# A change to a kernel

A Trainium2 kernel in raw Bass. Each change is traced through the code before it is run; then its result is given, and at the end why.

## The inputs

From the reference program:

~~~python
D_MODEL = 1024
BATCH = 1
SEQ = 512
DEPTH = 2
GDN_HEADS = D_MODEL // 256
GDN_DK = 128
GDN_DV = 128
GDN_QK_W = GDN_HEADS * GDN_DK
GDN_W = GDN_HEADS * GDN_DV
CONV_K = 4
CHUNK = 64
DIFF_HEADS = D_MODEL // 256
DIFF_D = 64
DIFF_W = DIFF_HEADS * 2 * DIFF_D
Q_BLOCK = 128
MIX_W = GDN_W + DIFF_W
D_FF = ((8 * D_MODEL // 3 + 127) // 128) * 128
ROPE_THETA = 10000.0
EPS = 1e-6
IN_SPLITS = (2 * GDN_QK_W + GDN_W,
             GDN_W,
             GDN_HEADS,
             GDN_HEADS,
             DIFF_W,
             DIFF_W,
             DIFF_W)
N_IN = sum(IN_SPLITS)
kernel_name = 'hybrid_gdn_diffattn_macaron'
_drawn_inputs = setup_inputs
def setup_inputs(seed: int = 0) -> dict:
    key = jax.random.key(seed)
    ks = iter(jax.random.split(key, 32))
    L = DEPTH
    conv_c = 2 * GDN_QK_W + GDN_W
    def nrm(k, shape, s):
        return jax.random.normal(k, shape, jnp.float32) * s
    def gain(k, shape):
        return 1.0 + 0.02 * jax.random.normal(k, shape, jnp.float32)
    dt = jnp.exp(jax.random.uniform(next(ks), (L, GDN_HEADS), jnp.float32,
                                    minval=math.log(1e-3), maxval=math.log(1e-1)))
    a_init = jax.random.uniform(next(ks), (L, GDN_HEADS), jnp.float32, minval=1.0, maxval=16.0)
    return {
        'x': nrm(next(ks), (BATCH, SEQ, D_MODEL), 1.0),
        'ffn1_norm': gain(next(ks), (L, D_MODEL)),
        'ffn1_w_gate': nrm(next(ks), (L, D_MODEL, D_FF), D_MODEL ** -0.5),
        'ffn1_w_up': nrm(next(ks), (L, D_MODEL, D_FF), D_MODEL ** -0.5),
        'ffn1_w_down': nrm(next(ks), (L, D_FF, D_MODEL), D_FF ** -0.5),
        'mix_norm': gain(next(ks), (L, D_MODEL)),
        'w_in': nrm(next(ks), (L, D_MODEL, N_IN), D_MODEL ** -0.5),
        'conv_w': nrm(next(ks), (L, CONV_K, conv_c), CONV_K ** -0.5),
        'a_log': jnp.log(a_init),
        'dt_bias': dt + jnp.log(-jnp.expm1(-dt)),
        'gdn_norm': gain(next(ks), (L, GDN_DV)),
        'lambda_q1': nrm(next(ks), (L, DIFF_D), 0.1),
        'lambda_k1': nrm(next(ks), (L, DIFF_D), 0.1),
        'lambda_q2': nrm(next(ks), (L, DIFF_D), 0.1),
        'lambda_k2': nrm(next(ks), (L, DIFF_D), 0.1),
        'diff_norm': gain(next(ks), (L, 2 * DIFF_D)),
        'w_out': nrm(next(ks), (L, MIX_W, D_MODEL), MIX_W ** -0.5),
        'ffn2_norm': gain(next(ks), (L, D_MODEL)),
        'ffn2_w_gate': nrm(next(ks), (L, D_MODEL, D_FF), D_MODEL ** -0.5),
        'ffn2_w_up': nrm(next(ks), (L, D_MODEL, D_FF), D_MODEL ** -0.5),
        'ffn2_w_down': nrm(next(ks), (L, D_FF, D_MODEL), D_FF ** -0.5),
        'final_norm': gain(next(ks), (D_MODEL,)),
    }
def setup_inputs(seed=0):
    import zlib
    import numpy as np
    out = dict(_drawn_inputs(seed))
    spreads = {}
    factors = {'ffn1_norm': 4.02,
     'gdn_norm': 22.509,
     'diff_norm': 19.321,
     'ffn2_norm': 5.942,
     'final_norm': 7.504,
     'lambda_q1': 3.331}
    for name, (base, spread) in spreads.items():
        noise = np.random.default_rng([zlib.crc32(name.encode()), seed]).standard_normal(out[name].shape)
        drawn = base * np.exp(spread * noise) if base else spread * noise
        out[name] = jnp.asarray(drawn.astype(out[name].dtype))
    for name, factor in factors.items():
        out[name] = (out[name] * factor).astype(out[name].dtype)
    return out
~~~

## The kernel

This version passes the check below. Parts that the changes do not touch are left out, as marked.

~~~python
import math
from contextlib import ExitStack
import numpy as np
import concourse.bass as bass
from concourse import mybir
F32 = mybir.dt.float32
F32R = mybir.dt.float32r
ACT = mybir.ActivationFunctionType
ALU = mybir.AluOpType
AX = mybir.AxisListType
P = 128
D = 1024
S = 512
DEPTH = 2
DFF = ((8 * D // 3 + 127) // 128) * 128
H = 4
DV = 128
CH = 64
DD = 64
EPS = 1e-6
KD = D // P
KF = DFF // P
NT = S // P
NCH = S // CH
COL_Q, COL_GATE = 0, 3 * H * P
COL_AB = COL_GATE + H * P
COL_DQ = COL_AB + 2 * H
COL_DV = COL_DQ + 2 * H * P
CONV_K = 4
UP_PAIRS = KF
DOWN_PAIRS = KF // 2
PROJ_PAIRS = 14
OUT_PAIRS = KD // 2
PAIR_UP = [0, UP_PAIRS + DOWN_PAIRS + PROJ_PAIRS + OUT_PAIRS]
PAIR_DOWN = [PAIR_UP[0] + UP_PAIRS, PAIR_UP[1] + UP_PAIRS]
PAIR_PROJ = PAIR_DOWN[0] + DOWN_PAIRS
PAIR_OUT = PAIR_PROJ + PROJ_PAIRS
PAIRS = PAIR_DOWN[1] + DOWN_PAIRS
ROW_CONV, ROW_G1, ROW_GM, ROW_G2, ROW_GDN, ROW_DIFF, ROW_FINAL = 0, 48, 56, 64, 72, 73, 74
ROWS = 82
CONV_OF = {0: 4, 1: 5, 2: 6, 3: 7, 4: 0, 5: 1, 6: 2, 7: 3, 12: 8, 13: 9, 14: 10, 15: 11}
ROPE_OF = {8: 0, 9: 1, 10: 2, 11: 3, 16: 4, 17: 5, 18: 6, 19: 7}
PROJ_COLS = [2 * P * c for c in (2, 3, 0, 1)] + [COL_DQ, COL_DQ + 2 * P, 8 * P, 10 * P] + \
            [COL_DQ + 2 * P * c for c in (2, 3, 4, 5)] + [COL_GATE, COL_GATE + 2 * P]
V_PAIR, GATE_PAIR = 10, 12
CONV_ORDER = {u: i for i, u in enumerate(CONV_OF)}
ROPE_ORDER = {u: i for i, u in enumerate(ROPE_OF)}
L2_BANKS = [4, 5, 7, 6]
SUM_BANK = 6
LN_EXP = "natural_log_exp_and_others"
CONSTS = ["ones", "ident", "tri", "suffix", "rot", "causal"] + [f"level{i}" for i in range(6)]
def shape_constants():
# ... lines 53 to 71 left out
        c[f"level{lv}"] = (i[:, None] // (2 * b) == i[None, :] // (2 * b)) & (i[:, None] % (2 * b) >= b) & (i[None, :] % (2 * b) < b)
    masks = np.stack([np.asarray(c[n], np.float32) for n in CONSTS], 1)
    inv = (1.0 / (np.float32(10000.0) ** (np.arange(0, DD, 2, dtype=np.float32) / np.float32(DD)))).astype(np.float32)
    ang = (np.arange(S, dtype=np.float32)[:, None] * inv[None, :]).astype(np.float32)
    angle = np.stack([np.tile(np.cos(ang).T, (4, 1)), np.tile(np.sin(ang).T, (4, 1))], 1).astype(np.float32)
    init = [0.8 - 0.6 * math.exp(-0.3 * layer) for layer in range(DEPTH)]
    lam = np.tile(np.array([[v, 1.0 - v] for v in init], np.float32)[:, None, :], (1, P, 1))
    return masks, angle, lam
SCAN_STEPS = [0, 0] + [1] * 16
def item_of(i):
    return i % H, NT - 1 - i // H
def mixer_steps():
    steps = [("first",), ("absplit",), ("conv", 0), ("conv", 1),
             ("proj", 2, 0), ("proj", 2, 1), ("ab",),
             ("proj", 3, 0), ("l2sum", 0), ("proj", 3, 1), ("abturn",),
             ("proj", 4, 0), ("l2sum", 1), ("proj", 4, 1),
             ("proj", 5, 0), ("l2sum", 2), ("proj", 5, 1), ("softplus",),
             ("proj", 6, 0), ("l2sum", 3), ("l2norm", 0), ("proj", 6, 1), ("logdecay",),
             ("proj", 7, 0), ("l2sum", 4), ("proj", 7, 1), ("decay",),
             ("proj", 8, 0), ("l2sum", 5), ("proj", 8, 1), ("decayed",),
             ("proj", 9, 0), ("l2sum", 6), ("proj", 9, 1), ("rope", 8),
             ("proj", 10, 0), ("l2sum", 7), ("proj", 10, 1), ("rope", 9), ("l2norm", 1)]
    solve = []
    for g in range(2):
        solve += [("prep", g), ("prepqk", g), ("level0", g)]
        for lv in range(1, 6):
            solve += [("right", g, lv), ("left", g, lv)]
        solve += [("turnkv", g), ("solved", g)]
    fill = [("proj", u, half) for u in range(11, 2 * PROJ_PAIRS) for half in range(2)]
    while fill or solve:
        if solve:
            steps.append(solve.pop(0))
        if fill:
            f = fill.pop(0)
            if f[2] == 0 and f[1] - 1 in ROPE_OF:
                steps.append(("rope", f[1] - 1))
            steps.append(f)
    scan = [(kind, j) for j in range(NCH) for kind in ("scan", "update")]
    ready, squared, summed, norms = [], [], [], []
    i = 0
    while i < H * NT + 3 or scan or ready or squared or summed:
        if i < H * NT + 3:
            steps.append(("attend", i))
            if i >= 3 and (i - 3) % H == H - 1:
                ready.append(("attention", NT - 1 - (i - 3) // H))
        for _ in range(SCAN_STEPS[i] if i < len(SCAN_STEPS) else 1):
            if scan:
                steps.append(scan.pop(0))
                if steps[-1][0] == "update" and steps[-1][1] % 2:
                    ready.append(("delta", steps[-1][1] // 2))
        for o in summed[:]:
            steps.append(("normed", o))
            summed.remove(o)
        for o in squared[:]:
            steps.append(("normsum", o))
            squared.remove(o)
            summed.append(o)
        if ready:
            norms.append(ready.pop(0))
            steps.append(("normsq", len(norms) - 1))
            squared.append(len(norms) - 1)
        i += 1
    return steps, norms
def build(nc, x_in, ffn1_w_gate, ffn1_w_up, ffn1_w_down, w_in, w_out, ffn2_w_gate, ffn2_w_up, ffn2_w_down,
          params_in, a_log, dt_bias, lambda_q1, lambda_k1, lambda_q2, lambda_k2, masks_in, angle_in, lam_in, out):
    ctx = ExitStack()
    with ctx:
        top = [16512]
        def at(name, cols, dt=F32, where=None):
            n = math.prod(cols)
            place = top[0] if where is None else where[0]
            t = nc.alloc_sbuf_tensor_at(name, [P] + list(cols), dt, offset=place)
            size = -(-n * 4 // 32) * 32
            if where is None:
                top[0] += size
            else:
                where[0] += size
            return t
        def sem(name):
            s = ctx.enter_context(nc.semaphore(name))
            layer_sems.append(s)
            return s
# ... lines 154 to 161 left out
        acc = at("acc", [S])
        sq = at("sq", [S])
# ... lines 164 to 173 left out
        qkv = at("qkv", [3 * H, S], F32, w)
        wT = at("wT", [NT, H, P], F32, w)
        qkT = at("qkT", [NT, H, P], F32, w)
        dqk = at("dqk", [2 * H, S], F32, w)
        V = at("V", [NT, H * P], F32, w)
        gate_at = w[0]
        gate = at("gate", [H, S], F32, w)
        state_at = w[0]
        state = at("state", [H, P], F32, w)
        vnew = at("vnew", [H, P], F32, w)
        solve = [w[0]]
        bM = [at(f"bM{s}", [H, P], F32, w) for s in range(2)]
        bB = [at(f"bB{s}", [H, P], F32, w) for s in range(2)]
        bT = [at(f"bT{s}", [H, P], F32, w) for s in range(2)]
        bU = [at(f"bU{s}", [H, P], F32, w) for s in range(2)]
        mixer_end = w[0]
        early = [gate_at]
        xin = at("xin", [S + CONV_K], F32, early)
        yconv = [at(f"yconv{s}", [S], F32, early) for s in range(2)]
        assert early[0] <= state_at
        early = [solve[0]]
        abw = at("abw", [KD, 2 * H], F32, early)
        abh = at("abh", [KD, 2 * H], F32R, early)
        abl = at("abl", [KD, 2 * H], F32R, early)
        abf = at("abf", [S], F32, early)
        solve = [top[0] + (mixer_end - 8 * S * 4 - top[0])]
# ... lines 200 to 223 left out
        def mask(name):
            return masks[:, CONSTS.index(name) - 1, :]
        def over_heads(ap):
            return ap.unsqueeze(1).broadcast_to([P, H, P])
        def over_cols(ap):
            return ap.unsqueeze(2).broadcast_to([P, H, P])
        psum = ctx.enter_context(nc.psum_tensor("psum", [P, 8, S], F32))
        ps = [psum[:, i] for i in range(8)]
        def heads(bank):
            return ps[bank][:].rearrange("p (h c) -> p h c", h=H)
        xtok = hh[:, 0:8, :].bitcast(F32)
        s_in = [ctx.enter_context(nc.semaphore(f"x_loaded{t}")) for t in range(NT)]
        s_const = ctx.enter_context(nc.semaphore("const_loaded"))
        s_turn = ctx.enter_context(nc.semaphore("turned"))
        s_kept = ctx.enter_context(nc.semaphore("turned_kept"))
        s_memset = ctx.enter_context(nc.semaphore("memset_done"))
# ... lines 240 to 243 left out
            def _(sp):
                sp.dma_start(ident0[:], masks_in[:, CONSTS.index("ident"), :]).then_inc(s_const, 16)
                sp.dma_start(ones[:], masks_in[:, CONSTS.index("ones"), :]).then_inc(s_const, 16)
                sp.dma_start(masks[:], masks_in[:, 1:, :]).then_inc(s_const, 16)
                sp.dma_start(angle[:], angle_in).then_inc(s_const, 16)
                for t in range(NT):
                    sp.dma_start(xstage[:, t, :], x_in[t * P:(t + 1) * P, :]).then_inc(s_in[t], 16)
            @block.tensor
            def _(pe):
                pe.wait_ge(s_const, 64)
                for t in range(NT):
                    pe.wait_ge(s_in[t], 16)
                    for q in range(2):
                        for j in range(4):
                            last = pe.transpose(ps[2 * t + q][:, j * P:(j + 1) * P],
                                                xstage[:, t, (4 * q + j) * P:(4 * q + j + 1) * P], ident0[:])
                        last.then_inc(s_turn, 1)
            @block.vector
            def _(dve):
                dve.memset(eps_c[:, 0:1], EPS).then_inc(s_memset, 1)
                dve.memset(eps_c[:, 1:2], -0.5 * math.log(P)).then_inc(s_memset, 1)
                for t in range(NT):
                    for q in range(2):
                        dve.wait_ge(s_turn, 2 * t + q + 1)
                        dve.tensor_copy(x[:, 4 * q:4 * q + 4, t * P:(t + 1) * P],
                                        ps[2 * t + q][:].rearrange("p (j c) -> p j c", j=4)).then_inc(s_kept, 1)
# ... lines 270 to 294 left out
        conv_done, silu_done, gate_done = sem("conv_done"), sem("silu_done"), sem("gate_done")
        rope_mm, rope_sin, rope_cos, rope_done = sem("rope_mm"), sem("rope_sin"), sem("rope_cos"), sem("rope_done")
        l2_sq, l2_mm, l2_r, l2_done = sem("l2_sq"), sem("l2_mm"), sem("l2_r"), sem("l2_done")
# ... lines 298 to 302 left out
        b_done, r_mm, r_done, du_mm, tu_done = (sem("b_done"), sem("r_mm"), sem("r_done"), sem("du_mm"),
                                                sem("tu_done"))
# ... lines 305 to 314 left out
        steps, norms = mixer_steps()
# ... lines 316 to 318 left out
        MIX_PARTS = 1 + 2 + 1 + 4
        def normed(o):
            kind, t = norms[o]
            tok = slice(t * P, (t + 1) * P)
            src, first = (qkv, 0) if kind == "delta" else (dqk, H)
            return (kind, t, src[:, 0:H, tok], xh[:, first:first + H, tok], xl[:, first:first + H, tok],
                    6 if o < 2 * NT - 1 else 4, (sq, acc)[o % 2])
        def norms_before(j):
            return sum(st[0] == "normsum" for st in steps[:steps.index(("update", j))])
        def updates_before(o):
            return sum(st[0] == "update" for st in steps[:steps.index(("normsum", o))])
        def flat(ap):
            return ap.rearrange("p h c -> p (h c)")
        def wait_half(engine, u):
            if u % 2 == 0:
                engine.wait_ge(half_done, u // 2 + 1)
            else:
                engine.wait_ge(pair_done, 2 + PAIR_PROJ + u // 2 + 1)
        def body(l):
            with nc.Block() as block:
                @block.sync
                def _(sp):
                    sp.dma_start(par[:], params_in[l]).then_inc(par_in, 16)
                    def load(n, slot, parts):
                        sp.wait_ge(lo_done, n + 1)
                        for dst, src in parts:
                            sp.dma_start(dst, src).then_inc(raw_in[slot], 16)
                    def load_up(f, i, slot):
                        mats = (ffn1_w_gate, ffn1_w_up) if f == 0 else (ffn2_w_gate, ffn2_w_up)
                        load(i + PAIR_UP[f], slot, [
                            (raw[:, slot, KD * a:KD * a + KD, :],
                             m[l].rearrange("(k p) (n c) -> n p k c", p=P, c=P)[i]) for a, m in enumerate(mats)])
                    def load_rows(n, slot, m, j):
                        rows_of = m[l].rearrange("(j k p) n -> j k p n", k=2, p=P)[j]
                        load(n, slot, [
                            (raw[:, slot, KD * a:KD * a + KD, :].rearrange("p m c -> p (m c)"), rows_of[a])
                            for a in range(2)])
                    def load_cols(n, slot, mat, col):
                        src = mat[l].rearrange("(k p) n -> p k n", p=P)
                        dst = raw[:, slot, :, :].rearrange("p (k a) c -> p k (a c)", a=2)
                        load(n, slot, [(dst[:, 4 * a:4 * a + 4, :], src[:, 4 * a:4 * a + 4, col:col + 2 * P])
                                       for a in range(2)])
                    def ffn(f):
                        down = ffn1_w_down if f == 0 else ffn2_w_down
                        with sp.Fori(0, UP_PAIRS // 2) as it:
                            for u in range(2):
                                load_up(f, it * 2 + u, (PAIR_UP[f] + u) % 2)
                        with sp.Fori(0, DOWN_PAIRS // 2) as it:
                            for u in range(2):
                                load_rows(it * 2 + u + PAIR_DOWN[f], (PAIR_DOWN[f] + u) % 2, down, it * 2 + u)
                        last = PAIR_DOWN[f] + DOWN_PAIRS - 1
                        load_rows(last, last % 2, down, DOWN_PAIRS - 1)
                    ffn(0)
                    for p in range(PROJ_PAIRS):
                        load_cols(PAIR_PROJ + p, (PAIR_PROJ + p) % 2, w_in, PROJ_COLS[p])
                        if p == 1:
                            sp.wait_ge(pair_done, 2 + PAIR_PROJ)
                            sp.dma_start(abw[:], w_in[l].rearrange("(k p) n -> p k n", p=P)[:, :, COL_AB:COL_AB + 2 * H])\
                              .then_inc(mix_in, 16)
# ... lines 378 to 386 left out
                def _(act):
                    def chained(counter=[0]):
                        counter[0] += 1
                        act.wait_ge(act_chain, counter[0])
                    def split(n, slot, k):
                        act.wait_ge(raw_in[slot], (k + 1) * 32)
                        act.wait_ge(pair_done, n + 1)
                        act.activation(wh[:, slot], raw[:, slot], ACT.Copy).then_inc(hi_done, 1)
                    def split_static(n):
                        if n < PAIRS:
                            split(n, n % 2, n // 2)
                    def heads_of_x(s, gain_row):
                        for m in range(KD):
# ... lines 400 to 407 left out
                            elif s and m == 0:
                                act.wait_ge(norm_mm, s)
                            act.activation((sq, rstd)[m % 2][:], x[:, m], ACT.Square).then_inc(sq_done, 1)
                        act.preload_act_table(ACT.Ln)
                    def norm_factor(s):
                        act.wait_ge(norm_mm, s + 1)
                        act.activation(sq[:], ps[7][:], ACT.Ln, scale=1.0 / D, bias=eps_c[:, 0:1]).then_inc(ln_done, 1)
                        act.wait_ge(ln_done, s + 1)
                        act.activation(rstd[:], sq[:], ACT.Exp, scale=-0.5).then_inc(rstd_done, 1)
                    def up_step(f, i):
                        q = i + UP_PAIRS * f
                        act.wait_ge(tg_done, q + 1)
                        act.activation(tg[:], tg[:], ACT.Silu).then_inc(sg_done, 1)
                        act.wait_ge(h_new, q + 1)
                        at_i = hh[:, i] if isinstance(i, int) else hh[:, bass.ds(i, 1)].rearrange("p a c -> p (a c)")
                        act.activation(at_i, tu[:], ACT.Copy).then_inc(hh_done, 1)
                    def ffn(f):
                        norm_factor(2 * f)
                        for i in range(2):
                            up_step(f, i)
                            split_static(PAIR_UP[f] + i + 2)
                        with act.Fori(1, UP_PAIRS // 2) as it:
                            for u in range(2):
                                n = PAIR_UP[f] + u + 2
                                up_step(f, it * 2 + u)
                                split(it * 2 + n, n % 2, it + n // 2)
                        for j in range(DOWN_PAIRS - 1):
                            split_static(PAIR_DOWN[f] + j + 2)
                    act.wait_ge(par_in, 16)
                    split_static(0)
                    heads_of_x(0, ROW_G1)
                    split_static(1)
                    ffn(0)
                    heads_of_x(1, ROW_GM)
                    split_static(PAIR_PROJ + 1)
                    def act_step(kind, *a):
                        if kind == "first":
                            norm_factor(1)
                        elif kind == "conv" or kind == "proj" and a[1] == 1:
                            u = a[0]
                            if u in CONV_OF:
                                c, n = CONV_OF[u], CONV_ORDER[u]
                                act.wait_ge(conv_done, n + 1)
                                act.activation(qkv[:, c], yconv[n % 2][:], ACT.Silu).then_inc(silu_done, 1)
                                if n < 2 * H:
                                    if n == 0:
                                        act.wait_ge(rstd_done, 2)
                                    elif n == 1:
                                        act.wait_ge(norm_mm, 2)
                                    else:
                                        act.wait_ge(l2_mm, n - 1)
                                    act.wait_ge(silu_done, n + 1)
                                    act.activation((sq, acc)[n % 2][:], qkv[:, c], ACT.Square).then_inc(l2_sq, 1)
                            elif u // 2 in (V_PAIR, V_PAIR + 1):
                                j, p = u % 2, u // 2 - V_PAIR
                                wait_half(act, u)
                                for b in range(2):
                                    i = act.activation(V[:, 2 * j + b, p * 256:(p + 1) * 256],
                                                       ps[u % 4][:, b * 256:(b + 1) * 256], ACT.Copy,
                                                       scale=rtok[:, 2 * j + b:2 * j + b + 1])
                                i.then_inc(v_evac, 1)
                            elif u // 2 >= GATE_PAIR:
                                c = u - 2 * GATE_PAIR
                                act.wait_ge(mix_evac, 20 + c + 1)
                                act.activation(gate[:, c], gate[:, c], ACT.Silu).then_inc(gate_done, 1)
                            if u % 2:
                                split_static(PAIR_PROJ + u // 2 + 2)
                        elif kind == "absplit":
                            act.wait_ge(mix_in, 16 * MIX_PARTS)
                            act.activation(abh[:], abw[:], ACT.Copy).then_inc(ab_hi, 1)
                        elif kind == "softplus":
                            act.wait_ge(lam_prod, 2)
                            act.activation(lsum[:], lsum[:], ACT.Exp).then_inc(lam_exp, 1)
                            act.activation(hpar[:, 0, :], hpar[:, 0, :], ACT.Exp).then_inc(spe_exp, 1)
                            act.wait_ge(spe_in, 1)
                            act.activation(gt[:], gt[:], ACT.Exp, scale=-1.0).then_inc(act_chain, 1)
                            act.activation(beta[:], ab[:, :, H:2 * H], ACT.Exp, scale=-1.0).then_inc(spe_exp, 1)
                            chained()
                            act.activation(gt[:], gt[:], ACT.Ln, bias=1.0).then_inc(spe_ln, 1)
                        elif kind == "decayed":
                            act.preload_act_table_set(LN_EXP)
                            act.wait_ge(gcol_mm, 1)
                            act.activation(ecol[:], ps[SUM_BANK][:, 128:128 + NT * H].rearrange("p (t h) -> p t h", h=H),
                                           ACT.Exp).then_inc(gcol_exp, 1)
# ... lines 492 to 495 left out
                        elif kind == "l2norm":
                            act.preload_act_table_set(LN_EXP)
                            for n in range(4 * a[0], 4 * a[0] + 4):
                                bank = L2_BANKS[n % 4]
                                act.wait_ge(l2_mm, n + 1)
                                act.activation(ps[bank][:], ps[bank][:], ACT.Ln, bias=eps_c[:, 0:1]).then_inc(act_chain, 1)
                            for n in range(4 * a[0], 4 * a[0] + 4):
# ... lines 503 to 551 left out
                        elif kind == "attend":
                            i, = a
                            if i == 0:
                                act.preload_act_table_set(LN_EXP)
                            q = i - 2
                            if 0 <= q < H * NT:
                                n = (item_of(q)[1] + 1) * P
                                if q >= 2:
                                    act.wait_ge(pv_mm, q - 1)
                                act.wait_ge(at_mm, q + 1)
                                act.activation(flat(attT[q % 2][:])[:, 0:n], ps[5][:, 0:n], ACT.Copy).then_inc(at_done, 1)
                            if i < H * NT:
                                n, b = (item_of(i)[1] + 1) * P, i % 3
                                act.wait_ge(mx_done, i + 1)
                                for s in range(2):
                                    act.activation(prob[b][:, s, 0:n], ps[2 * (i % 2) + s][:, 0:n], ACT.Exp,
                                                   bias=mx[:, b, s:s + 1], accum_out=ssum[:, b, s:s + 1]).then_inc(p_done, 1)
                            q = i - 3
                            if q >= 0:
                                h, t = item_of(q)
                                act.wait_ge(pv_mm, q + 1)
                                act.activation(dqk[:, h, t * P:(t + 1) * P], ps[7][:, 0:P], ACT.Copy).then_inc(pv_done, 1)
                        elif kind == "normsq":
                            o, = a
                            which, t, src = normed(o)[:3]
                            if which == "delta":
# ... lines 578 to 582 left out
                            elif o == 0:
                                act.wait_ge(l2_mm, 2 * H)
                            dst = (sq, acc)[o % 2]
                            act.activation(dst[:].rearrange("p (h c) -> p h c", h=H), src, ACT.Square).then_inc(hn_sq, 1)
                        elif kind == "normsum":
                            o, = a
# ... lines 589 to 607 left out
                def _(dve):
                    counter = [0]
                    def link(ins):
                        counter[0] += 1
                        ins.then_inc(dve_chain, 1)
                        dve.wait_ge(dve_chain, counter[0])
                    def split(n, slot):
                        dve.wait_ge(hi_done, n + 1)
                        dve.tensor_tensor(wl[:, slot], raw[:, slot], wh[:, slot].bitcast(F32), ALU.subtract)\
                           .then_inc(lo_done, 1)
                    def split_static(n):
                        if n < PAIRS:
                            split(n, n % 2)
                    def rest_of_x(s, gain_row, m):
                        dve.wait_ge(xh_done, KD * s + m + 1)
                        dve.scalar_tensor_tensor(xl[:, m], x[:, m], par[:, gain_row + m:gain_row + m + 1],
                                                 xh[:, m].bitcast(F32), ALU.mult, ALU.subtract).then_inc(x_chunk, 1)
                    def add_to_x(s, factor, gain_row, ready, lag=1):
                        for m in range(KD):
                            ready(m)
                            dve.scalar_tensor_tensor(x[:, m], ps[m][:], factor, x[:, m], ALU.mult, ALU.add)\
                               .then_inc(x_new, 1)
                            if gain_row is not None and m >= lag:
                                rest_of_x(s, gain_row, m - lag)
                        if gain_row is not None:
                            for m in range(KD - lag, KD):
                                rest_of_x(s, gain_row, m)
# ... lines 635 to 662 left out
                        def ready(m):
                            if m < KD - 1:
                                dve.wait_ge(down_done, (KD - 1) * f + m + 1)
                            else:
                                dve.wait_ge(pair_done, 2 + PAIR_DOWN[f] + DOWN_PAIRS)
# ... lines 668 to 675 left out
                    def dve_step(kind, *a):
                        if kind == "conv" or kind == "proj" and a[1] == 1:
# ... lines 678 to 681 left out
                            if u in CONV_OF:
# ... lines 683 to 692 left out
                                if n >= 2:
                                    dve.wait_ge(silu_done, n - 1)
                                for k in range(CONV_K):
                                    tap = par[:, ROW_CONV + 12 * k + c:ROW_CONV + 12 * k + c + 1]
# ... lines 697 to 700 left out
                                        ins = dve.scalar_tensor_tensor(y[:], src, tap, y[:], ALU.mult, ALU.add)
                                    if k < CONV_K - 1:
                                        link(ins)
                                ins.then_inc(conv_done, 1)
                            elif u in ROPE_OF:
                                dve.scalar_tensor_tensor(dqk[:, ROPE_OF[u]], ps[bank][:], DD ** -0.5 if ROPE_OF[u] < H else 1.0,
                                                         rstd[:], ALU.mult, ALU.mult).then_inc(mix_evac, 1)
                            elif u // 2 >= GATE_PAIR:
                                if u == 2 * GATE_PAIR:
                                    dve.wait_ge(silu_done, 3 * H)
                                dve.tensor_tensor(gate[:, u - 2 * GATE_PAIR], ps[bank][:], rstd[:], ALU.mult)\
                                   .then_inc(mix_evac, 1)
                            if u % 2:
                                split_static(PAIR_PROJ + u // 2 + 2)
                        elif kind == "rope":
                            u, = a
                            o = ROPE_ORDER[u]
                            dve.wait_ge(rope_mm, o + 1)
                            if o:
                                dve.wait_ge(rope_done, o)
                            dve.tensor_tensor(turned[:], ps[u % 4][:], angle[:, 1], ALU.mult).then_inc(rope_sin, 1)
                        elif kind == "absplit":
                            dve.wait_ge(ab_hi, 1)
                            dve.tensor_tensor(abl[:], abw[:], abh[:].bitcast(F32), ALU.subtract).then_inc(ab_split, 1)
                            for i in range(2):
                                link(dve.tensor_tensor(state[:, 2 * i, 0:DD], state[:, 2 * i, 0:DD],
# ... lines 727 to 757 left out
                        elif kind == "l2norm":
                            for n in range(4 * a[0], 4 * a[0] + 4):
                                c = n + 4 if n < 4 else n - 4
                                dve.wait_ge(l2_r, n + 1)
                                dve.tensor_tensor(qkv[:, c], qkv[:, c], ps[L2_BANKS[n % 4]][:], ALU.mult).then_inc(l2_done, 1)
                        elif kind == "prep":
                            g, = a
# ... lines 765 to 771 left out
                        elif kind == "prepqk":
                            g, = a
                            for s in range(2):
# ... lines 775 to 785 left out
                                dve.wait_ge(qk_mm, o + 1)
                                dve.tensor_tensor(qkT[:, t], heads(4 + 2 * s), bT[s][:], ALU.mult).then_inc(qkT_done, 1)
                        elif kind == "level0":
                            g, = a
# ... lines 790 to 792 left out
                                link(dve.tensor_tensor(bB[s][:], bM[s][:], over_heads(mask("level0")), ALU.mult))
                                dve.tensor_tensor(bT[s][:], over_heads(mask("ident")), bB[s][:], ALU.subtract)\
                                   .then_inc(t0_done, 1)
                        elif kind == "left":
                            g, lv = a
                            for s in range(2):
# ... lines 799 to 803 left out
                                else:
                                    dve.wait_ge(tu_done, g * 18 + (lv - 2) * 4 + 2 * s + 2)
                                if lv < 5:
                                    dve.tensor_tensor(bT[s][:], bT[s][:], heads(5 + 2 * s), ALU.subtract).then_inc(tu_done, 1)
                                dve.tensor_tensor(bU[s][:], bU[s][:], heads(4 + 2 * s), ALU.subtract).then_inc(tu_done, 1)
                        elif kind == "turnkv":
                            g, = a
# ... lines 811 to 886 left out
                def _(pool):
                    def sums_of_squares(s):
                        if s == 2:
                            pool.wait_ge(hn_done, 2 * NT)
                        for m in range(1, KD):
                            o = KD * s + m + 1
                            pool.wait_ge(sq_done, o)
                            if m == 1:
                                pool.tensor_tensor(acc[:], sq[:], rstd[:], ALU.add).then_inc(acc_done, 1)
                            else:
                                pool.wait_ge(acc_done, (KD - 1) * s + m - 1)
                                pool.tensor_tensor(acc[:], acc[:], (sq, rstd)[m % 2][:], ALU.add).then_inc(acc_done, 1)
                    def pool_step(kind, *a):
                        if kind == "rope":
# ... lines 901 to 922 left out
                        elif kind == "level0" or kind == "left" and a[1] < 5:
                            g, lv = a if kind == "left" else (a[0], 0)
                            for s in range(2):
# ... lines 926 to 929 left out
                                pool.tensor_tensor(bB[s][:], bM[s][:], over_heads(mask(f"level{lv + 1}")), ALU.mult)\
                                    .then_inc(b_done, 1)
                        elif kind == "normsum" and norms[a[0]][0] == "delta":
                            o, = a
# ... lines 934 to 943 left out
                def _(pe):
                    def three(o, wh_t, wl_t, mh, ml, start, stop):
                        pe.matmul(o, wh_t, mh, start=start, stop=False)
                        pe.matmul(o, wh_t, ml, start=False, stop=False)
                        return pe.matmul(o, wl_t, mh, start=False, stop=stop)
                    def up_pair(f, i, n, first=False):
                        slot, bank = n % 2, 2 * ((n - PAIR_UP[f]) % 2)
                        pe.wait_ge(lo_done, (i + PAIR_UP[f]) + 3)
                        if not first and not (isinstance(i, int) and i < 2):
                            pe.wait_ge(up_evac, i + UP_PAIRS * f - 1)
                        for k in range(KD):
                            for a in range(2):
                                if first:
                                    pe.wait_ge(x_chunk, KD * 2 * f + min(max(k + 1, a + 1), KD))
                                last = three(ps[bank + a][:], wh[:, slot, KD * a + k], wl[:, slot, KD * a + k],
                                             xh[:, k], xl[:, k], k == 0, k == KD - 1)
                        last.then_inc(pair_done, 1)
                    def down_pair(f, j, n, first=False, final=False):
                        slot = n % 2
                        pe.wait_ge(lo_done, (j + PAIR_DOWN[f]) + 3)
# ... lines 964 to 980 left out
                    def norm_product(s):
                        pe.wait_ge(acc_done, (KD - 1) * (s + 1))
                        pe.matmul(ps[7][:], ones[:], acc[:], start=True, stop=True).then_inc(norm_mm, 1)
                    def ffn(f):
                        up_pair(f, 0, PAIR_UP[f], first=True)
                        norm_product(2 * f)
                        up_pair(f, 1, PAIR_UP[f] + 1)
                        with pe.Fori(1, UP_PAIRS // 2) as it:
                            for u in range(2):
                                up_pair(f, it * 2 + u, PAIR_UP[f] + u)
                        down_pair(f, 0, PAIR_DOWN[f], first=True)
                        for j in range(1, DOWN_PAIRS - 1):
                            down_pair(f, j, PAIR_DOWN[f] + j)
                        down_pair(f, DOWN_PAIRS - 1, PAIR_DOWN[f] + DOWN_PAIRS - 1, final=True)
                    pe.sem_inc(pair_done, 2)
                    ffn(0)
                    def pe_step(kind, *a):
# ... lines 998 to 1063 left out
                        elif kind == "l2sum":
                            n, = a
                            pe.wait_ge(l2_sq, n + 1)
                            if n >= 4:
                                pe.wait_ge(l2_done, n - 3)
# ... lines 1069 to 1074 left out
                            pe.matmul(ps[L2_BANKS[n % 4]][:], ones[:], (sq, acc)[n % 2][:], start=True, stop=True)\
                              .then_inc(l2_mm, 1)
                        elif kind == "prep":
                            g, = a
# ... lines 1079 to 1114 left out
                        elif kind == "right":
                            g, lv = a
                            for s in range(2):
                                o = (g * 5 + lv - 1) * 2 + s
                                pe.wait_ge(b_done, o + 1)
                                if lv == 1:
                                    pe.wait_ge(u0_done, 2 * g + s + 1)
                                else:
                                    pe.wait_ge(tu_done, g * 18 + (lv - 2) * 4 + 2 * s + 2)
                                for h in range(H):
                                    last = pe.matmul(ps[4 + 2 * s][:, h * P:(h + 1) * P], bB[s][:, h], bU[s][:, h],
# ... lines 1126 to 1140 left out
                        elif kind == "turnkv":
                            g, = a
                            if g == 0:
                                pe.wait_ge(silu_done, 3 * H)
                            for s in range(2):
                                o = 2 * g + s
                                tok = slice(o * P, (o + 1) * P)
                                pe.wait_ge(tu_done, g * 18 + 16 + s + 1)
                                for h in range(H):
                                    last = pe.transpose(ps[4 + 2 * s][:, h * P:(h + 1) * P], qkv[:, H + h, tok], mask("ident"))
# ... lines 1151 to 1275 left out
        f_sq, f_acc, f_mm, f_ln, f_r, f_y, f_turn, f_kept, f_out, f_id = (
            ctx.enter_context(nc.semaphore(n)) for n in
            ("f_sq", "f_acc", "f_mm", "f_ln", "f_r", "f_y", "f_turn", "f_kept", "f_out", "f_id"))
        with nc.Block() as block:
            @block.sync
            def _(sp):
                sp.dma_start(ident0[:], masks_in[:, CONSTS.index("ident"), :]).then_inc(f_id, 16)
                for t in range(NT):
                    sp.wait_ge(f_kept, 2 * (t + 1))
                    sp.dma_start(out[t * P:(t + 1) * P, :], xstage[:, t, :]).then_inc(f_out, 16)
                sp.wait_ge(f_out, 16 * NT)
            @block.scalar
            def _(act):
                for m in range(KD):
                    if m >= 2:
                        act.wait_ge(f_acc, m - 1)
                    dst = (sq, rstd)[m % 2]
                    act.activation(dst[:], x[:, m], ACT.Square).then_inc(f_sq, 1)
                act.wait_ge(f_mm, 1)
                act.wait_ge(f_acc, KD)
                act.activation(sq[:], ps[0][:], ACT.Ln, scale=1.0 / D, bias=eps_c[:, 0:1]).then_inc(f_ln, 1)
                act.wait_ge(f_ln, 1)
                act.activation(rstd[:], sq[:], ACT.Exp, scale=-0.5).then_inc(f_r, 1)
            @block.vector
            def _(dve):
                for m in range(KD):
                    dve.wait_ge(f_sq, m + 1)
                    src = (sq, rstd)[m % 2]
                    if m == 0:
                        dve.tensor_copy(acc[:], src[:]).then_inc(f_acc, 1)
                    else:
                        dve.wait_ge(f_acc, m)
                        dve.tensor_tensor(acc[:], acc[:], src[:], ALU.add).then_inc(f_acc, 1)
                dve.wait_ge(f_r, 1)
                for m in range(KD):
# ... lines 1311 to 1317 left out
            def _(pe):
                pe.wait_ge(f_acc, KD)
                pe.matmul(ps[0][:], ones[:], acc[:], start=True, stop=True).then_inc(f_mm, 1)
                pe.wait_ge(f_id, 16)
                pe.wait_ge(f_ln, 1)
                for t in range(NT):
                    for q in range(2):
                        pe.wait_ge(f_y, 4 * (q + 1))
                        for j in range(4):
                            last = pe.transpose(ps[2 * t + q][:, j * P:(j + 1) * P], x[:, 4 * q + j, t * P:(t + 1) * P],
                                                ident0[:])
                        last.then_inc(f_turn, 1)
_INS = ["x", "ffn1_w_gate", "ffn1_w_up", "ffn1_w_down", "w_in", "w_out", "ffn2_w_gate", "ffn2_w_up", "ffn2_w_down"]
_SMALL = ["a_log", "dt_bias", "lambda_q1", "lambda_k1", "lambda_q2", "lambda_k2"]
def params_of(inputs):
    cols = [inputs["conv_w"], inputs["ffn1_norm"], inputs["mix_norm"], inputs["ffn2_norm"], inputs["gdn_norm"],
            inputs["diff_norm"], np.broadcast_to(inputs["final_norm"], (DEPTH, D))]
    rows = np.concatenate([np.asarray(c).reshape(DEPTH, -1, P) for c in cols], 1)
    return np.ascontiguousarray(rows.transpose(0, 2, 1))
def kernel(**inputs):
# ... lines 1338 to 1345 left out
    for name, a in given + [("masks", masks), ("angle", angle), ("lam", lam)]:
        arrays[f"in_{name}"] = a
        args.append(nc.dram_tensor(f"in_{name}", a.shape, mybir.dt.from_np(a.dtype), kind="ExternalInput").ap())
    args.append(nc.dram_tensor("out", [S, D], F32, kind="ExternalOutput").ap())
# ... lines 1350 to 1353 left out
~~~

## The check

Each version is built for the chip and then run in the instruction-level simulator with its race detector on. The run must end, and the outputs must be finite and agree with the reference within bounds. A version can fail by a data race, a semaphore race, a deadlock, NaN or inf, wrong values, a read of memory that it has not written, or a refusal by the build. The simulator fills memory that was never written with NaN and refuses most reads of bytes that still belong to an earlier tile.

## Change 1, to the kernel above

~~~diff
--- before.py
+++ after.py
@@ -81,16 +81,16 @@
 def item_of(i):
     return i % H, NT - 1 - i // H
 def mixer_steps():
-    steps = [("first",), ("absplit",), ("conv", 0), ("conv", 1),
+    steps = [("first",), ("absplit",), ("conv", 0), ("conv", 1), ("rests", 2),
              ("proj", 2, 0), ("proj", 2, 1), ("ab",),
-             ("proj", 3, 0), ("l2sum", 0), ("proj", 3, 1), ("abturn",),
+             ("proj", 3, 0), ("l2sum", 0), ("proj", 3, 1), ("rests", 3), ("abturn",),
              ("proj", 4, 0), ("l2sum", 1), ("proj", 4, 1),
-             ("proj", 5, 0), ("l2sum", 2), ("proj", 5, 1), ("softplus",),
-             ("proj", 6, 0), ("l2sum", 3), ("l2norm", 0), ("proj", 6, 1), ("logdecay",),
-             ("proj", 7, 0), ("l2sum", 4), ("proj", 7, 1), ("decay",),
-             ("proj", 8, 0), ("l2sum", 5), ("proj", 8, 1), ("decayed",),
-             ("proj", 9, 0), ("l2sum", 6), ("proj", 9, 1), ("rope", 8),
-             ("proj", 10, 0), ("l2sum", 7), ("proj", 10, 1), ("rope", 9), ("l2norm", 1)]
+             ("proj", 5, 0), ("l2sum", 2), ("proj", 5, 1), ("rests", 4),
+             ("proj", 6, 0), ("l2sum", 3), ("softplus",), ("l2norm", 0), ("proj", 6, 1),
+             ("proj", 7, 0), ("logdecay",), ("proj", 7, 1), ("rests", 5), ("l2sq", 4), ("l2sq", 5),
+             ("proj", 8, 0), ("l2sum", 4), ("decay",), ("proj", 8, 1), ("l2sum", 5), ("l2sq", 6), ("l2sq", 7), ("decayed",),
+             ("proj", 9, 0), ("proj", 9, 1), ("l2sum", 6), ("l2sum", 7), ("rests", 6),
+             ("proj", 10, 0), ("rope", 8), ("l2norm", 1), ("proj", 10, 1), ("rope", 9)]
     solve = []
     for g in range(2):
         solve += [("prep", g), ("prepqk", g), ("level0", g)]
@@ -98,19 +98,27 @@
             solve += [("right", g, lv), ("left", g, lv)]
         solve += [("turnkv", g), ("solved", g)]
     fill = [("proj", u, half) for u in range(11, 2 * PROJ_PAIRS) for half in range(2)]
+    last = [solve.pop(), solve.pop()]
     while fill or solve:
+        late = []
         if solve:
             steps.append(solve.pop(0))
-        if fill:
-            f = fill.pop(0)
-            if f[2] == 0 and f[1] - 1 in ROPE_OF:
-                steps.append(("rope", f[1] - 1))
-            steps.append(f)
+        for _ in range(2 if steps[-1][0] in ("prep", "prepqk", "level0") else 1):
+            if fill:
+                f = fill.pop(0)
+                if f[2] == 1 and f[1] - 1 in ROPE_OF:
+                    late.append(("rope", f[1] - 1))
+                steps.append(f)
+                if f[2] == 1 and f[1] % 2:
+                    late.append(("rests", f[1] // 2 + 2))
+        steps += late
     scan = [(kind, j) for j in range(NCH) for kind in ("scan", "update")]
     ready, squared, summed, norms = [], [], [], []
     i = 0
     while i < H * NT + 3 or scan or ready or squared or summed:
         if i < H * NT + 3:
+            if last:
+                steps.append(last.pop())
             steps.append(("attend", i))
             if i >= 3 and (i - 3) % H == H - 1:
                 ready.append(("attention", NT - 1 - (i - 3) // H))
@@ -183,8 +191,8 @@
         vnew = at("vnew", [H, P], F32, w)
         solve = [w[0]]
         bM = [at(f"bM{s}", [H, P], F32, w) for s in range(2)]
+        bT = [at(f"bT{s}", [H, P], F32, w) for s in range(2)]
         bB = [at(f"bB{s}", [H, P], F32, w) for s in range(2)]
-        bT = [at(f"bT{s}", [H, P], F32, w) for s in range(2)]
         bU = [at(f"bU{s}", [H, P], F32, w) for s in range(2)]
         mixer_end = w[0]
         early = [gate_at]
@@ -445,11 +453,13 @@
                             norm_factor(1)
                         elif kind == "conv" or kind == "proj" and a[1] == 1:
                             u = a[0]
+                            if u % 2:
+                                split_static(PAIR_PROJ + u // 2 + 2)
                             if u in CONV_OF:
                                 c, n = CONV_OF[u], CONV_ORDER[u]
                                 act.wait_ge(conv_done, n + 1)
                                 act.activation(qkv[:, c], yconv[n % 2][:], ACT.Silu).then_inc(silu_done, 1)
-                                if n < 2 * H:
+                                if n < H:
                                     if n == 0:
                                         act.wait_ge(rstd_done, 2)
                                     elif n == 1:
@@ -470,12 +480,16 @@
                                 c = u - 2 * GATE_PAIR
                                 act.wait_ge(mix_evac, 20 + c + 1)
                                 act.activation(gate[:, c], gate[:, c], ACT.Silu).then_inc(gate_done, 1)
-                            if u % 2:
-                                split_static(PAIR_PROJ + u // 2 + 2)
+                        elif kind == "l2sq":
+                            n, = a
+                            act.wait_ge(l2_mm, n - 1)
+                            act.wait_ge(silu_done, n + 1)
+                            act.activation((sq, acc)[n % 2][:], qkv[:, n - H], ACT.Square).then_inc(l2_sq, 1)
                         elif kind == "absplit":
                             act.wait_ge(mix_in, 16 * MIX_PARTS)
                             act.activation(abh[:], abw[:], ACT.Copy).then_inc(ab_hi, 1)
                         elif kind == "softplus":
+                            act.preload_act_table_set(LN_EXP)
                             act.wait_ge(lam_prod, 2)
                             act.activation(lsum[:], lsum[:], ACT.Exp).then_inc(lam_exp, 1)
                             act.activation(hpar[:, 0, :], hpar[:, 0, :], ACT.Exp).then_inc(spe_exp, 1)
@@ -562,6 +576,10 @@
                                 act.activation(flat(attT[q % 2][:])[:, 0:n], ps[5][:, 0:n], ACT.Copy).then_inc(at_done, 1)
                             if i < H * NT:
                                 n, b = (item_of(i)[1] + 1) * P, i % 3
+                                if i == 0:
+                                    act.wait_ge(b_done, 20)
+                                elif i == 1:
+                                    act.wait_ge(tu_done, 36)
                                 act.wait_ge(mx_done, i + 1)
                                 for s in range(2):
                                     act.activation(prob[b][:, s, 0:n], ps[2 * (i % 2) + s][:, 0:n], ACT.Exp,
@@ -710,8 +728,8 @@
                                     dve.wait_ge(silu_done, 3 * H)
                                 dve.tensor_tensor(gate[:, u - 2 * GATE_PAIR], ps[bank][:], rstd[:], ALU.mult)\
                                    .then_inc(mix_evac, 1)
-                            if u % 2:
-                                split_static(PAIR_PROJ + u // 2 + 2)
+                        elif kind == "rests":
+                            split_static(PAIR_PROJ + a[0])
                         elif kind == "rope":
                             u, = a
                             o = ROPE_ORDER[u]
~~~

### Trace

1. Hunks in order.
   - `mixer_steps` head: adds `("rests", k)` and `("l2sq", n)`, moves `softplus`, `logdecay`, `decay`, `l2sum` 4-7, `rope` 8/9 and `l2norm` 1.
   - Fill loop: two halves after `prep`, `prepqk` and `level0`; ropes come after the half; `turnkv` 1 and `solved` 1 are held in `last` for the attention loop.
   - Buffers: `bT` is placed before `bB`.
   - ACT proj: `split_static` goes before the silu; squares inline only for n < H; new branch `l2sq`; table preload in `softplus`; `attend` waits `b_done` 20 (i=0) and `tu_done` 36 (i=1).
   - DVE: `split_static` moves into branch `rests`.

2. Does DVE still split every pair once, in order? Previously u = 1, 3, ..., 27 gave offsets 2, 3, ..., 15. The head now lists rests 2, 3, 4, 5, 6. The fill appends `f[1] // 2 + 2` at odd u with half 1: u=11 gives 7, u=13 gives 8, up to u=27 giving 15. All fourteen are present and ascending, so `lo_done` counts are unchanged.

3. Is the fill loop complete? `fill` has 17*2 = 34 halves. `solve` has 2*(3+10+2) = 30 entries, less two popped = 28. Six of the 28 are prep kinds, so 28 + 6 = 34 halves; both lists empty together, and no iteration lacks a solve step. First trips: prep 0 takes (11,0),(11,1), then rope 10, rests 7; prepqk takes unit 12, then rope 11; level0 takes unit 13, then rests 8. Ropes 16-19 follow units 17-20.

4. Can a late rope collide with its bank's next user? Rope u uses `ps[u % 4]`, next taken by unit u+4. Rope 8 falls between the halves of unit 10 (bank 2), before unit 12; rope 19 follows unit 20, before 23. Order stays 8, 9, 10, 11, 16..19, matching `ROPE_ORDER`. The bank wait in PE's `proj` is left out, but its partner, the DVE rope, is earlier in step order in every case.

5. Can ACT's earlier split deadlock? At u=1 `split(PAIR_PROJ+2)` waits for PE pair 0 and for a load gated on the split of pair 0; neither needs this silu. At u=3 it needs pair 1, after PE's `l2sum 0`, which needs `l2_sq` 1 from ACT conv 0, already issued. At u=5 it needs pair 2, behind `l2sum` 1 and 2, i.e. `l2_sq` 3 from ACT's u=2. At u=7 it needs pair 3, behind `l2sum 3` (`l2_sq` 4 from ACT u=3). At u=9 it needs pair 4, behind `l2sum` 4 and 5, which need `l2_sq` 6: ACT's `l2sq` 4 and 5 come after proj 7. No cycle appears.

6. DVE side: rests 3 waits `hi_done` from ACT u=3, whose split is now ahead of the silu and of the square that waits `l2_mm` 2. PE reaches `l2sum 1` only after abturn. Would rests 3, standing before DVE's abturn, hang? With the old ACT order, hi_done would follow the square waiting on `l2_mm` 2, which follows PE abturn. The new order, split first, removes that dependence.

7. `l2sq`: `CONV_OF` sends units 4-7 to n = 4..7 with c = 0..3, and `qkv[:, n - H]` gives 0..3. Buffer reuse: n=4 waits `l2_mm` 3, so the product of n=2 has read `sq`; n=5 waits 4; n=7 waits 6 (`l2sum 5`, placed before it). `silu_done` n+1 orders the read. PE's `l2sum 4` waits `l2_done` 1, `l2sum 7` waits 4, both from `l2norm 0`. `l2norm 1` waits `l2_mm` 8, issued earlier. The inline `n < H` case keeps its waits.

8. Bank 6 is both `SUM_BANK` and `L2_BANKS[3]`. `l2sum 3` and `l2norm 0` precede logdecay, decay and decayed; `l2sum 7` follows decayed. That relative order is as before. Any guard in the left-out `l2sum` lines points at an earlier producer. Softplus still precedes `l2norm 0`, so the `act_chain` counting keeps its order there.

9. Conv buffers under `gate`: u=24 waits `silu_done` 12. `turnkv` 0 also waits 12 on PE; 13 solve steps precede it with 16 halves, units 11-18, so units 12-15 are issued. No hang.

10. Overlay. The second `solve` start is `mixer_end - 16384`, the start of bM: eight tiles of 2048 bytes. The prob/attT declarations are left out; three `prob` of [2, S] (4096 bytes each) plus two attT of 2048 fill it exactly. If placed in that order, prob 0 is bM, prob 1 is bT, prob 2 is bB, attT is bU. The abw/abh/abl/abf overlay takes 256*3 + 2048 = 2816 bytes, within bM, untouched by the swap.

11. Does attend 0 overwrite bM in use? `b_done` counts 5 levels * 2 slots * 2 groups = 20, all pool reads of bM. DVE's `level0` read precedes `mx_done` 1 on DVE's strict FIFO. Whether `turnkv` or `solved` touches bM is in left-out lines.

12. Attend 1 and bT: `tu_done` per group is 4*4 + 2 = 18, so 36 is the final bU update, after level 5's products have read bT. Can `tu_done` 36 hang? Its DVE step is before `turnkv` 1. Attend 2 and bB/attT: PE has issued `solved` 1 before the products of attend 1 and 2; MATMULs complete in program order, as the Trainium skill's tensor engine page states, and `mx_done` 3 and `at_mm` 1 follow them. This fits `turnkv` using bB, the likely reason for the swap.

13. PSUM: attend 0 scores use banks 0-1, attend 1 banks 2-3; `turnkv`/`solved` use 4-7. Bank 5 is first needed by attention for item 0's transpose, and the first scan is at i=2, both after `solved` 1 if that transpose is issued at i ≥ 1. Their guards on DVE's reads are left out. `last.pop()` yields turnkv first, then solved, the right order.

14. The preload in softplus selects tables holding exp and ln; later Silu work already followed such preloads in `decayed`.

15. No printed line shows a race or a cycle. The riskiest access is ACT's write of prob 0 and prob 1 over solver buffers while group 1 is still finishing; `act.wait_ge(b_done, 20)` and `act.wait_ge(tu_done, 36)` close it as far as printed. A race through the hidden turnkv/solved buffers is the remaining risk. The forecast is a pass.

Verdict before the run: it passes the check (chance of passing: 80 in 100).

### Result

The version passed the check.

## Why change 1 passed

A near version deadlocked:

~~~text
DeadlockException: Deadlock detected!
simulate(): machine quiescent with 45 timeline(s) still parked — deadlock:
  core 0 I-1728: parked on SemWait { wait: SyncWait { sync_type: semaphore, id: 156, ant_name: Some("rope_done"), wait_mode: sem_ge_imm, wait_value: Some(2), wait_reg: None }, receive_overhead_ns: 7 }
  core 0 I-2493: parked on SemWait { wait: SyncWait { sync_type: semaphore, id: 155, ant_name: Some("rope_cos"), wait_mode: sem_ge_imm, wait_value: Some(3), wait_reg: None }, receive_overhead_ns: 8 }
[cut]
~~~

From that version to this one:

~~~diff
--- before.py
+++ after.py
@@ -91,5 +91,5 @@
              ("proj", 8, 0), ("l2sum", 4), ("decay",), ("proj", 8, 1), ("l2sum", 5), ("l2sq", 6), ("l2sq", 7), ("decayed",),
              ("proj", 9, 0), ("proj", 9, 1), ("l2sum", 6), ("l2sum", 7), ("rests", 6),
-             ("proj", 10, 0), ("rope", 8), ("l2norm", 1), ("proj", 10, 1)]
+             ("proj", 10, 0), ("rope", 8), ("l2norm", 1), ("proj", 10, 1), ("rope", 9)]
     solve = []
     for g in range(2):
~~~

One place where this change can break is the rope sequence. The fill loop starts at unit 11 and appends `("rope", f[1] - 1)`, so the first rope it can emit is 10. Ropes 8 and 9 must come from the hand-written head. There `("rope", 8)` follows `("proj", 10, 0)`, and the line ends `("proj", 10, 1), ("rope", 9)]`. With the fill's 10, 11 and 16 to 19, all eight entries of `ROPE_ORDER` are issued in order.

The near version differs only in lacking `("rope", 9)`. Its units still carry fixed ordinals: rope 10 has `o = 2`, so DVE runs `dve.wait_ge(rope_mm, o + 1)` and `dve.wait_ge(rope_done, o)`. Only rope 8 comes before it, so `rope_done` can reach only 1. The message shows I-1728 parked on `rope_done` 2 and I-2493 on `rope_cos` 3. Both thresholds are those of ordinal 2, with one increment missing. The message names no engine, and the other rope waits are left out, so the exact pair is likely rather than shown.

The rule comes from the code: semaphore targets are absolute ordinals, so every ordinal needs its step.

The trace in hindsight. The forecast was right. The deciding step is 4, which recounts the order "8, 9, 10, 11, 16..19"; step 3 shows that the fill begins with rope 10. Neither says that dropping the head's rope 9 would hang. Recounted: 14 rests, 34 halves against 28 + 6, `b_done` 20, `tu_done` 36, eight tiles of 2048 bytes making 16384. Step 10's placement of prob and attT, and its sizes, are guesses over left-out lines. Steps 11 to 13 lean on left-out `turnkv`, `solved` and attention lines, and steps 4 and 8 on left-out guards. The pass settles those doubts for the simulator only; the chip is not run.

To carry over. When a change splits a step list between a hand-written head and a generated tail, and waits use fixed ordinals, list every ordinal's step across the join and confirm that none is missing or out of order.
